# A change to a kernel

A Trainium2 kernel in Tile. Each change is traced through the code before it is run; then its result is given, and at the end why.

## The inputs

From the reference program:

~~~python
D_MODEL = 1024
BATCH = 1
SEQ = 256
DEPTH = 1
CHUNK = 64
D_CONV = D_MODEL
CONV_WIDTH = 31
D_SGU = D_MODEL
SGU_BLOCK = 128
SGU_GROUPS = 8
SGU_GROUP_DIM = D_SGU // SGU_GROUPS
D_IN = 2 * D_CONV + 2 * D_SGU + 2 * D_MODEL
SPLITS = (D_CONV, 2 * D_CONV, 2 * D_CONV + 2 * D_SGU, 2 * D_CONV + 2 * D_SGU + D_MODEL)
N_EXPERTS = 32
TOP_K = 4
D_EXPERT = D_MODEL
SWIGLU_LIMIT = 7.0
SWIGLU_ALPHA = 1.702
MOE_BLOCK = 128
LN_EPS = 1e-5
DEEPNORM_ALPHA = float((2 * DEPTH) ** 0.25)
DEEPNORM_BETA = float((8 * DEPTH) ** -0.25)
RET_WIDTH = D_MODEL
RET_HEADS = 8
RET_HEAD_DIM = RET_WIDTH // RET_HEADS
RET_CHUNK = 128
ROPE_BASE = 10000.0
LRU_WIDTH = D_MODEL
LRU_BLOCKS = 8
LRU_BLOCK_DIM = LRU_WIDTH // LRU_BLOCKS
LRU_C = 8.0
CONV_WIDTH_2 = 4
MIX_WIDTH = RET_WIDTH + LRU_WIDTH
IN_SPLITS = (RET_WIDTH, 2 * RET_WIDTH, 3 * RET_WIDTH, 4 * RET_WIDTH, 4 * RET_WIDTH + LRU_WIDTH)
IN_WIDTH = 4 * RET_WIDTH + 2 * LRU_WIDTH
NORM_EPS = 1e-6
DEPTH_3 = 2
N_MIXERS = 2
def setup_inputs(seed=0):
    out = dict(first_inputs(seed))
    for name, value in second_inputs(seed + 1).items():
        if name != "x":
            out[name + "_2"] = value
    for name, value in third_inputs(seed + 2).items():
        if name != "x":
            out[name + "_3"] = value
    return out
def setup_inputs(seed=0):
    import zlib
    import numpy as np
    out = dict(_drawn_inputs(seed))
    spreads = {}
    factors = {'b_in': 6.262,
     'conv_b': 8.0,
     'ln_a_g': 7.749,
     'ln_a_b': 8.0,
     'b_a': 8.0,
     'ln_v_g': 8.0,
     'ln_v_b': 8.0,
     'b_s': 4.489,
     'b_b': 8.0,
     'b_out': 3.607,
     'b_router': 7.708,
     'b_gu': 5.667,
     'b_dn': 8.0,
     'conv_b_2': 2.85,
     'gate_a_b_2': 33.825,
     'gate_x_b_2': 8.0,
     'gla_norm_3': 5.39,
     'gla_head_gain_3': 37.019,
     's5_norm_3': 48.888,
     's5_lam_re_3': 64.0,
     's5_lam_im_3': 32.232,
     's5_log_dt_3': 32.832,
     's5_b_re_3': 45.808,
     's5_b_im_3': 45.088,
     's5_c_re_3': 44.368,
     's5_c_im_3': 45.592,
     's5_b_glu_3': 59.282,
     'final_norm_3': 30.79}
    for name, (base, spread) in spreads.items():
        noise = np.random.default_rng([zlib.crc32(name.encode()), seed]).standard_normal(out[name].shape)
        drawn = base * np.exp(spread * noise) if base else spread * noise
        out[name] = __import__('jax').numpy.asarray(drawn.astype(out[name].dtype))
    for name, factor in factors.items():
        out[name] = (out[name] * factor).astype(out[name].dtype)
    return out
~~~

## The kernel

This version passes the check below. Parts that the changes do not touch are left out, as marked.

~~~python
import math
from contextlib import ExitStack
import numpy as np
import concourse.bass as bass
import concourse.tile as tile
from concourse import mybir
from concourse.masks import make_identity
F32 = mybir.dt.float32
F32R = mybir.dt.float32r
I32 = mybir.dt.int32
U32 = mybir.dt.uint32
AF = mybir.ActivationFunctionType
# ... lines 13 to 16 left out
P = 128
T = 256
# ... lines 19 to 26 left out
_a, _b, _c = list(range(1, 8)), list(range(8, 16)), list(range(16, 32))
# ... lines 28 to 47 left out
class Stream:
    def __init__(self, K, ctx, name, plan, nw, nh):
        self.K, self.plan, self.nw, self.ahead = K, plan, nw, nh - 1
        self.wp = ctx.enter_context(K.tc.tile_pool(name=f"wp_{name}", bufs=nw, reuse_waits="tile"))
        self.hl = ctx.enter_context(K.tc.tile_pool(name=f"hl_{name}", bufs=nh, reuse_waits="tile"))
        self.tiles, self.used = [], 0
# ... lines 54 to 56 left out
    def load(self):
        K, plan = self.K, self.plan
        while len(self.tiles) < len(plan) and len(self.tiles) < self.used + self.nw:
# ... lines 60 to 62 left out
            for rows, src in srcs:
                shp = [src.shape[i] for i in range(1, len(src.shape))]
# ... lines 65 to 69 left out
                K.nc.sync.dma_start(o, src)
# ... lines 71 to 80 left out
    def split(self):
        K, nc = self.K, self.K.nc
# ... lines 83 to 94 left out
        hi = self.hl.tile([P, 2, 512], F32R, tag="wh", name="wh")
        lo = self.hl.tile([P, 2, 512], F32R, tag="wl", name="wl")
        nc.scalar.activation(hi, w[:, k0:k0 + 2], AF.Copy)
        K.lo_engine().tensor_sub(lo, w[:, k0:k0 + 2], hi.bitcast(F32))
# ... lines 99 to 111 left out
class Kern:
    def __init__(self, tc, I, out):
        self.tc, self.nc, self.I, self.out = tc, tc.nc, I, out
# ... lines 115 to 117 left out
    def tick(self):
        for item in list(self.bg):
# ... lines 120 to 131 left out
    def background(self, gen, n):
        item = (gen, n)
        self.bg.append(item)
        return item
    def setup(self, ctx):
        tc, nc, I = self.tc, self.nc, self.I
        self.cst = ctx.enter_context(tc.tile_pool(name="cst", bufs=1))
        self.sm = ctx.enter_context(tc.tile_pool(name="sm", bufs=2))
        self.dr = ctx.enter_context(tc.tile_pool(name="dr", bufs=1, space=DRAM))
        self.pd = ctx.enter_context(tc.tile_pool(name="pd", bufs=4, space=PSUM))
# ... lines 142 to 159 left out
    def act_pool(self, ctx, name, bufs, nb4=2):
# ... lines 161 to 163 left out
    def a8(self, name, dt=F32, shape=(P, 8, T), bufs=None):
        return self.ap.tile(list(shape), dt, tag="a8", name=name, bufs=self.n8)
    def stream(self, ctx, name, plan, nw, nh):
        self.ws = Stream(self, ctx, name, plan, nw, nh)
# ... lines 168 to 172 left out
        ps = [self.pd.tile([P, 512], F32, tag="pd", name="pt") for _ in range(2)]
# ... lines 174 to 189 left out
        ps = [self.pd.tile([P, 2, T], F32, tag="pd", name="pt") for _ in range(2)]
# ... lines 191 to 219 left out
    def ln_rows(self, src, dst, eps=LN_EPS):
        nc = self.nc
        st = self.sm.tile([P, 2, 6], F32, tag="bst", name="bst")
        for h in range(2):
            nc.vector.bn_stats(st[:, h], src[:, h * 512:(h + 1) * 512])
        mv = self.sm.tile([P, 2], F32, tag="bmv", name="bmv")
        nc.vector.bn_aggr(mv, st.rearrange("p a b -> p (a b)"))
# ... lines 227 to 235 left out
        bufs = {None: self.nb4, "a8": self.n8}.get(tag) if pool is None else None
# ... lines 237 to 242 left out
    def to_T(self, xn, xh, xl, g=None, b=None, nchunk=8, perm=False, keep=None):
        nc = self.nc
        for k in range(0, nchunk, 2):
# ... lines 246 to 249 left out
            for q in range(2):
# ... lines 251 to 258 left out
                if b is None:
                    nc.scalar.activation(oh, pi, AF.Copy, scale=gg)
# ... lines 261 to 264 left out
                else:
                    v = keep[:, kk] if keep is not None else self.ap.tile([P, T], F32, tag="tv", name="tv")
                    nc.vector.tensor_scalar(v, pi, gg, b(kk), op0=ALU.mult, op1=ALU.add)
                    nc.scalar.activation(oh, v, AF.Copy)
                    nc.vector.tensor_sub(ol, v, oh.bitcast(F32))
    def block1(self, ctx):
        nc, I = self.nc, self.I
# ... lines 272 to 283 left out
        self.stream(ctx, "block1", plan, 9, 3)
# ... lines 285 to 306 left out
        xn = self.a8("xn", shape=(P, 2, D))
# ... lines 308 to 310 left out
        for k in range(0, 8, 2):
# ... lines 312 to 315 left out
            nc.scalar.activation(xnT[:, k:k + 2], ps, AF.Copy)
# ... lines 317 to 331 left out
            v = self.ap.tile([P, T], F32, tag="tv", name="tv")
# ... lines 333 to 348 left out
        for n in range(2):
# ... lines 350 to 354 left out
                s = self.ap.tile([P, T], F32, tag="tv", name="sg")
# ... lines 356 to 359 left out
            if n == 0:
                self.lo_cycle = [nc.gpsimd] * 5 + [nc.vector]
                taps = self.background(conv_taps(), 7)
# ... lines 363 to 365 left out
        v = self.a8("v", shape=(P, 2, D))
# ... lines 367 to 388 left out
        def mix():
            for g in range(8):
# ... lines 391 to 393 left out
                t1 = self.ap.tile([P, 2, P], F32, tag="tv", name="tmix")
                bs = bsb[:, g * P:(g + 1) * P]
                nc.vector.tensor_add(t1, ps, bs[:, None, :].to_broadcast([P, 2, P]))
                nc.vector.tensor_mul(t1, t1, u[:, g].rearrange("p (n i) -> p n i", n=2))
                t1f = t1.rearrange("p n i -> p (n i)")
                nc.scalar.activation(ybh[:, g], t1f, AF.Copy)
                nc.vector.tensor_sub(ybl[:, g], t1f, ybh[:, g].bitcast(F32))
                yield
        mixing = self.background(mix(), 1)
# ... lines 403 to 415 left out
        def conv_norm():
# ... lines 417 to 420 left out
            nc.scalar.activation(mean, pm, AF.Copy, scale=1.0 / D)
# ... lines 422 to 431 left out
            for k in range(0, 8, 2):
                nc.vector.tensor_mul(conv[:, k:k + 2], conv[:, k:k + 2], r[:, None, :].to_broadcast([P, 2, T]))
                for kk in (k, k + 1):
                    t1 = self.ap.tile([P, T], F32, tag="tv", name="ya")
                    nc.scalar.activation(t1, conv[:, kk], AF.Silu, scale=self.V("ln_a_g", kk), bias=self.V("ln_a_b", kk))
                    nc.scalar.activation(yah[:, kk], t1, AF.Copy)
                    nc.vector.tensor_sub(yal[:, kk], t1, yah[:, kk].bitcast(F32))
                yield
        norm = self.background(conv_norm(), 1)
# ... lines 441 to 451 left out
        xb = self.a8("xb", shape=(P, 2, D))
# ... lines 453 to 455 left out
        for n in range(2):
            def ev_a(m, ps, n=n):
                c = 4 * n + m
                t1 = self.ap.tile([P, T], F32, tag="tv", name="tm")
                nc.vector.scalar_tensor_tensor(t1, ps, self.V("b_a", c), ga[:, c], op0=ALU.add, op1=ALU.mult)
                nc.gpsimd.tensor_add(t1, t1, gb[:, c])
                nc.scalar.activation(mh[:, c], t1, AF.Copy)
                nc.vector.tensor_sub(ml[:, c], t1, mh[:, c].bitcast(F32))
            self.dense_tr([(yah, yal, 0)], 8, ev_a)
        p1g, p1b = self.rowb("post1_g", eng=nc.sync), self.rowb("post1_b", eng=nc.sync)
        rr = self.a8("rr", shape=(P, 2, D))
# ... lines 467 to 476 left out
    def moe(self, ctx):
        tc, nc, I = self.tc, self.nc, self.I
# ... lines 479 to 491 left out
        for k in range(0, 8, 2):
# ... lines 493 to 496 left out
            nc.scalar.activation(h2T[:, k:k + 2], ps, AF.Copy)
# ... lines 498 to 587 left out
        nc.scalar.activation(AWT, pt, AF.Copy)
# ... lines 589 to 603 left out
        for t in range(2):
            for n in range(2):
                pb = self.px.tile([P, 512], F32, tag="px", name="pb")
                nc.tensor.matmul(pb, AWT[:, 1, t], bdn[:, n * 512:(n + 1) * 512], start=True, stop=True)
                nc.scalar.activation(y[:, t, n * 512:(n + 1) * 512], pb, AF.Copy)
# ... lines 609 to 631 left out
        def gather(r, J):
# ... lines 633 to 638 left out
            for k0 in range(0, 8, per):
# ... lines 640 to 645 left out
                nc.scalar.activation(xg[:, k0:k0 + n, :M], pg, AF.Copy)
# ... lines 647 to 654 left out
            nc.scalar.activation(cT, pt, AF.Copy)
# ... lines 656 to 659 left out
            ps = [self.pd.tile([P, 512], F32, tag="pd", name="pgu") for _ in range(npt)]
# ... lines 661 to 697 left out
        def down_product(J, act, td):
# ... lines 699 to 701 left out
            for h0 in range(0, nh, 4):
# ... lines 703 to 706 left out
                nc.scalar.activation(aT[:, h0:h0 + n], pt, AF.Copy)
# ... lines 708 to 715 left out
        def down(r, J, act, td, cT):
            po = down_product(J, act, td)
            ob = m2.tile([P, 2, 512], F32, tag="act", name="ob", bufs=3)
            for n in range(2):
                nc.scalar.activation(ob[:, n], po[n], AF.Copy)
# ... lines 721 to 784 left out
                    ps = [self.pd.tile([P, 512], F32, tag="pd", name="pgu") for _ in range(4)]
# ... lines 786 to 806 left out
    def split_T(self, src, oh, ol, lo_eng=None):
        nc = self.nc
        nc.scalar.activation(oh, src, AF.Copy)
# ... lines 810 to 817 left out
    def block2(self, ctx):
        tc, nc, I = self.tc, self.nc, self.I
# ... lines 820 to 845 left out
        xn = self.a8("xn", shape=(P, 2, D))
# ... lines 847 to 855 left out
        for n in range(2):
            def ev_x(m, ps, n=n):
                c = 4 * n + m
                nc.scalar.activation(xlp[:, c, 3:3 + T], ps, AF.Copy)
# ... lines 860 to 865 left out
        gw = self.a8("gw", shape=(P, 16, P))
# ... lines 867 to 891 left out
        rec = self.background(recurrence(), 1)
        v = self.a8("v", shape=(P, 2, D))
        for n in range(2):
            def ev_v(t, ps, n=n):
                nc.scalar.activation(v[:, t, n * 512:(n + 1) * 512], ps, AF.Copy)
            self.dense_tok(hs, 8, ev_v)
        qk = []
        for nm in ("qT", "kT"):
            dst = self.a8(nm, shape=(P, 4, 2, T))
            for n in range(2):
                def ev_q(i, ps, n=n, dst=dst):
                    t1 = ap.tile([P, 2, T], F32, tag="rot", name="rot")
                    t2 = ap.tile([P, 2, T], F32, tag="rot", name="rot")
                    nc.vector.tensor_mul(t1, ps, cs)
                    nc.vector.tensor_mul(t2, ps, sc)
                    pr = 2 * n + i
                    nc.vector.tensor_sub(dst[:, pr, 0], t1[:, 0], t1[:, 1])
# ... lines 909 to 912 left out
        self.finish(rec)
        def retention():
            po = None
            for h in range(8):
# ... lines 917 to 925 left out
                st = ap.tile([P, 384], F32, tag="st", name="st", bufs=3)
                nc.vector.tensor_mul(st[:, 0:256], ps[:, 0:256], dec)
                nc.vector.tensor_mul(st[:, 256:384], ps[:, 256:384], dec[:, 0:P])
# ... lines 929 to 931 left out
                nc.tensor.matmul(po[0][:, h % 4], st[:, 0:P], v[:, 0, vh], start=True, stop=True)
                nc.tensor.matmul(po[1][:, h % 4], st[:, P:T], v[:, 0, vh], start=True, stop=False)
                nc.tensor.matmul(po[1][:, h % 4], st[:, 256:384], v[:, 1, vh], start=False, stop=True)
# ... lines 935 to 947 left out
        ret = self.background(retention(), 1)
        ylh, yll = self.a8("ylh", F32R), self.a8("yll", F32R)
        for n in range(2):
            def ev_gl(m, ps, n=n):
                c = 4 * n + m
                t1 = ap.tile([P, T], F32, tag="tv", name="sgl")
                nc.scalar.activation(t1, ps, AF.Silu)
                nc.vector.tensor_mul(t1, t1, xc[:, c])
                self.split_T(t1, ylh[:, c], yll[:, c])
            self.dense_tr(hs, 8, ev_gl)
        self.finish(ret)
        for n in range(2):
            def ev_gr(t, ps, n=n):
                s_ = slice(n * 512, (n + 1) * 512)
                t1 = ap.tile([P, 512], F32, tag="rot", name="sgr")
                nc.scalar.activation(t1, ps, AF.Silu)
                nc.vector.tensor_mul(v[:, t, s_], v[:, t, s_], t1)
# ... lines 965 to 972 left out
        sn = self.a8("sn", shape=(P, 2, D))
# ... lines 974 to 977 left out
    def gla(self, ctx):
        tc, nc, I = self.tc, self.nc, self.I
# ... lines 980 to 984 left out
        xn = self.a8("xn", shape=(P, 2, D))
# ... lines 986 to 988 left out
        wrs = self.a8("wrs", F32R, shape=(P, 2, 8, P))
# ... lines 990 to 1002 left out
        rT = ap.tile([16, T], F32, tag="tv", name="rT")
# ... lines 1004 to 1007 left out
        mn, ab, bc = (ap.tile(list(sh4), F32, tag="g4", name=n_, bufs=6) for n_ in ("mn", "ab", "bc"))
        en, qg, kg = (ap.tile(list(sh4), F32, tag="g4", name=n_, bufs=6) for n_ in ("en", "qg", "kg"))
# ... lines 1010 to 1041 left out
        gates = self.background(gate_chain(), 1)
# ... lines 1043 to 1047 left out
        v = [self.a8(f"v{t}", shape=(P, 2 * D)) for t in range(2)]
        z = [self.a8(f"z{t}", shape=(P, 2 * D)) for t in range(2)]
        for n in range(4):
            def ev_v(t, ps, n=n):
                nc.scalar.activation(v[t][:, n * 512:(n + 1) * 512], ps, AF.Copy)
# ... lines 1053 to 1060 left out
        for t in range(2):
# ... lines 1062 to 1070 left out
            nc.scalar.activation(keT[:, t], pk, AF.Copy)
# ... lines 1072 to 1103 left out
        for n in range(4):
# ... lines 1105 to 1108 left out
            chain = self.background(head(n), 2)
# ... lines 1110 to 1120 left out
    def to_T2(self, z, off, xh, xl, g):
        nc = self.nc
        for k in range(0, 8, 2):
# ... lines 1124 to 1128 left out
            for q in range(2):
# ... lines 1130 to 1133 left out
                nc.scalar.activation(oh, pi, AF.Copy, scale=g(kk))
                nc.vector.scalar_tensor_tensor(ol, pi, g(kk), oh.bitcast(F32), op0=ALU.mult, op1=ALU.subtract)
    def s5_prep(self, pool):
        tc, nc, I = self.tc, self.nc, self.I
# ... lines 1138 to 1144 left out
        self.s5_n8 = self.cst.tile([P, 16, 2, 4], F32, name="s5_n8")
        pt_ = lambda shape, name, tag=None: pp.tile(shape, F32, name=name, **({"tag": tag} if tag else {}))
# ... lines 1147 to 1160 left out
        dt, lr, li, er, kq, r, s1, s2_, co, t1 = (w[:, i] for i in range(10))
# ... lines 1162 to 1181 left out
        V.tensor_scalar(t1, co, -2.0, 1.0, op0=ALU.mult, op1=ALU.add)
        V.tensor_mul(pw[:, 1, 0], er, t1)
        V.tensor_mul(pw[:, 1, 1], er, s1)
        V.tensor_mul(t1, er, co)
        V.tensor_scalar(s2_, er, -1.0, None, op0=ALU.add)
        V.scalar_tensor_tensor(s2_, t1, -2.0, s2_, op0=ALU.mult, op1=ALU.add)
        yield
        V.tensor_mul(den, lre, lre)
        V.tensor_mul(t1, lim, lim)
        V.tensor_add(den, den, t1)
        V.reciprocal(den, den)
        V.tensor_mul(cr, s2_, lre)
        V.tensor_mul(t1, pw[:, 1, 1], lim)
        V.tensor_add(cr, cr, t1)
# ... lines 1196 to 1198 left out
        V.tensor_mul(t1, s2_, lim)
        V.tensor_sub(ci, ci, t1)
        V.tensor_mul(ci, ci, den)
        yield
        ta, tb = lr, li
        for o in range(2, 9):
            a, b = o // 2, o - o // 2
            V.tensor_mul(ta, pw[:, a, 0], pw[:, b, 0])
            V.tensor_mul(tb, pw[:, a, 1], pw[:, b, 1])
            V.tensor_sub(pw[:, o, 0], ta, tb)
            V.tensor_mul(ta, pw[:, a, 0], pw[:, b, 1])
            V.tensor_mul(tb, pw[:, a, 1], pw[:, b, 0])
            V.tensor_add(pw[:, o, 1], ta, tb)
            yield
        V.tensor_scalar(pw[:, :, 2], pw[:, :, 1], -1.0, None, op0=ALU.mult)
        p8 = lambda c: pw[:, 8, c].rearrange("p (q m) -> p m q", q=4)
        for dst, c0, c1 in ((self.s5_l8, 0, 0), (self.s5_n8, 2, 1)):
            G.tensor_copy(dst[:, :, 0], p8(c0))
            G.tensor_copy(dst[:, :, 1], p8(c1))
        yield
        def step(i):
            q, b = divmod(i, 4)
            ms = slice(16 * q + 4 * b, 16 * q + 4 * b + 4)
            bc = pp.tile([P, 4, 4, 16], F32, tag="bc", name="bc", bufs=2)
            nc.sync.dma_start(bc, I["s5_bc"][i])
            br, bi, ce, cf = (bc[:, j] for j in range(4))
            Bb = pt_([P, 2, 4, 16], "Bb")
            bt = pt_([P, 4, 16], "bt")
            wide = lambda a_: a_[:, ms, None].to_broadcast([P, 4, 16])
            for o, (a0, a1, op) in enumerate((((br, cr), (bi, ci), ALU.subtract), ((bi, cr), (br, ci), ALU.add))):
                V.tensor_mul(Bb[:, o], a0[0], wide(a0[1]))
                V.tensor_mul(bt, a1[0], wide(a1[1]))
                V.tensor_tensor(Bb[:, o], Bb[:, o], bt, op=op)
            bk = blk[i % 2]
            for g2 in range(2):
                rows = slice(64 * g2, 64 * g2 + 64)
                V.tensor_copy(bk[rows, :, :, 16 * g2:16 * g2 + 16], Bb[rows].rearrange("p c r i -> p r c i"))
            yield
            def expand(dst, x0, x1, m0, neg):
                t_ = pt_([P, 4, 8, 16], "et", "et")
                xb = lambda x: x[:, :, None, :].to_broadcast([P, 4, 8, 16])
                pb = lambda c: pw[:, m0:m0 + 8, c, ms].rearrange("p j r -> p r j")[:, :, :, None].to_broadcast([P, 4, 8, 16])
                for c, (c0, c1, op) in enumerate(((0, 1, ALU.subtract), (2, 0, ALU.subtract) if neg else (1, 0, ALU.add))):
                    o = dst[:, :, c].rearrange("p r (j i) -> p r j i", i=16)
                    G.tensor_tensor(t_, xb(x1), pb(c1), op=ALU.mult)
                    G.tensor_tensor(o, xb(x0), pb(c0), op=ALU.mult)
                    G.tensor_tensor(o, o, t_, op=op)
                    yield
            bl = pt_([P, 4, 2, P], "bl", "bl")
            yield from expand(bl, Bb[:, 0], Bb[:, 1], 1, False)
            bo = pt_([P, 4, 2, 2, 64], "bo")
            for r0 in range(0, 4, 2):
                pt = self.px.tile([P, 2, 2, P], F32, tag="px", name="pbl")
                for k in range(4):
                    nc.tensor.transpose(pt[:, k // 2, k % 2], bl[:, r0 + k // 2, k % 2], self.ident)
                for k in range(2):
                    nc.scalar.activation(bo[:, r0 + k].rearrange("p g c n -> p c g n"),
                                         pt[:, k].rearrange("p c (g n) -> p c g n", g=2), AF.Copy)
            nc.sync.dma_start(self.Bd[b, q // 2, :, q % 2], bo.rearrange("p r g c n -> p (r g) (c n)"))
            yield
            cm = pt_([P, 4, 2, P], "cm")
            yield from expand(cm, ce, cf, 0, True)
            for g2 in range(2):
                for c in range(2):
                    nc.sync.dma_start(self.Cd[b, q // 2, 64 * c:64 * c + 64, q % 2, g2:8:2], cm[64 * g2:64 * g2 + 64, :, c])
            pk = self.px.tile([P, P], F32, tag="px", name="pkt")
            for r in range(4):
                for c in range(2):
                    nc.tensor.matmul(pk[32 * r:32 * r + 32], bk[:, r, c], cm[:, r, c], start=c == 0, stop=c == 1)
            kt = ks[i % 2]
            nc.scalar.activation(kt[:, 7:15].rearrange("p t i -> p (t i)"), pk, AF.Copy)
            V.tensor_add(kt[:, 7], kt[:, 7], dd[:, i])
            nc.sync.dma_start(self.Kd[b, q].rearrange("g i t o -> (g i) (t o)"), kt.rearrange("p t i -> p (t i)"))
            yield
        for i in range(16):
            yield from step(i)
    def plan_s5(self):
        I = self.I
        def taps(b, h):
            return [(slice(16 * jr, 16 * jr + 16),
                     bass.AP(tensor=self.Kd.tensor, offset=self.Kd.offset + (32 * b + 16 * h) * 3840 + 16 * jr,
                             ap=[[240, 16], [3840, 16], [1, P]])) for jr in range(8)]
        bd = lambda b: [("r", self.Bd[b, h]) for h in range(2)]
# ... lines 1282 to 1288 stand in the diff
        tc, nc, I = self.tc, self.nc, self.I
# ... lines 1290 to 1296 stand in the diff
        ws.prime()
        hx = b16("hx", F32R, shape=(P, 2, 8, T))
        hh, hl = hx[:, 0], hx[:, 1]
        self.to_T(xn, hh, hl, g=lambda k: self.V("s5_norm", k))
        hs = [(hh, hl, 0)]
        vv = b16("vv", shape=(P, 32, 8, 16))
        for q in range(4):
            def ev_u(t, ps, q=q):
                for jl in range(4):
                    jr = 7 - (4 * t + jl)
                    o = vv[32 * q:32 * q + 32, :, jr]
                    i_ = ps[32 * jl:32 * jl + 32].rearrange("p (g i) -> p g i", i=16)
                    if jl % 2:
                        nc.vector.tensor_copy(o, i_)
                    else:
                        nc.scalar.activation(o, i_, AF.Copy)
            self.dense_tok(hs, 8, ev_u)
        U = b16("U", shape=(P, 32, P))
        for g0 in range(0, 32, 4):
            pt = self.px.tile([P, 4, P], F32, tag="px", name="pu")
            for i in range(4):
                nc.tensor.transpose(pt[:, i], vv[:, g0 + i].rearrange("p j i -> p (j i)"), self.ident)
            if g0 % 8:
                nc.vector.tensor_copy(U[:, g0:g0 + 4], pt)
            else:
                nc.scalar.activation(U[:, g0:g0 + 4], pt, AF.Copy)
        zr = b16("zr", shape=(P, 16, 2, P))
        for b in range(4):
            bm = [t_.rearrange("p (q g m) -> p q g m", q=2, g=8) for t_ in ws.raws(2)]
            for r0 in range(0, 4, 2):
                pz = self.pd.tile([P, 2, 2, 2, 64], F32, tag="pd", name="pz")
                for r in range(2):
                    for g2 in range(2):
                        g = 2 * (r0 + r) + g2
                        for q in range(4):
                            nc.tensor.matmul(pz[32 * q:32 * q + 32, r, :, g2], U[:, 8 * b + g, 32 * q:32 * q + 32],
                                             bm[q // 2][:, q % 2, g], start=True, stop=True)
                o = zr[:, 4 * b + r0:4 * b + r0 + 2].rearrange("p r c m -> p (r c m)")
                i_ = pz.rearrange("p r c g n -> p (r c g n)")
                if r0:
                    nc.vector.tensor_copy(o, i_)
                else:
                    nc.scalar.activation(o, i_, AF.Copy)
        zin = b16("zin", shape=(P, 32, P))
        for m0 in range(0, 16, 2):
            pt = self.px.tile([P, 4, 4, 32], F32, tag="px", name="pzt")
            for i in range(4):
                nc.tensor.transpose(pt[:, i].rearrange("p q n -> p (q n)"), zr[:, m0 + i // 2, i % 2], self.ident)
            o = zin[:, :, 8 * m0:8 * m0 + 16].rearrange("p n (a q) -> p a q n", q=4)
            if m0 % 4:
# ... lines 1347 to 1387 stand in the diff
            t_ = [a_.rearrange("p (q g m) -> p q g m", q=2, g=8) for a_ in ws.raws(4)]
            cm, wm = t_[:2], t_[2:]
            Y = ap.tile([P, 8, 8, 16], F32, tag="Y", name="Y", bufs=2)
            for g0 in range(0, 8, 4):
                py = self.px.tile([P, 4, P], F32, tag="px", name="py")
                for i in range(4):
                    g = g0 + i
                    for q in range(4):
                        nc.tensor.matmul(py[32 * q:32 * q + 32, i], U[:, 8 * b + g, 32 * q:32 * q + 32],
                                         wm[q // 2][:, q % 2, g], start=True, stop=False)
                    for q in range(4):
                        nc.tensor.matmul(py[32 * q:32 * q + 32, i], st2[:, 8 * b + g, q], cm[q // 2][:, q % 2, g],
                                         start=False, stop=True)
                nc.vector.tensor_copy(Y[:, :, g0:g0 + 4], py.rearrange("p g (j i) -> p j g i", i=16))
            for j0 in range(0, 8, 4):
                pt = self.px.tile([P, 4, P], F32, tag="px", name="pyt")
                for j in range(4):
                    nc.tensor.transpose(pt[:, j], Y[:, j0 + j].rearrange("p g i -> p (g i)"), self.ident)
                dst = yT[:, 4 * b:4 * b + 4, 32 * j0:32 * j0 + P].rearrange("p q (j n) -> p j q n", n=32)
                nc.scalar.activation(dst, pt.rearrange("p j (q n) -> p j q n", n=32), AF.Gelu_apprx_tanh)
            s_ = slice(4 * b, 4 * b + 4)
# ... lines 1409 to 1420 stand in the diff
            def ev_g(m, ps, n=n):
# ... lines 1422 to 1429 stand in the diff
        self.nc.sync.dma_start(fg, bass.AP(tensor=I["rows"].tensor, offset=I["rows"][ROWS.index("final_norm")].offset,
                                           ap=[[0, P], [1, D]]))
        for n in range(2):
            def ev_o(t, ps, n=n):
                s_ = slice(n * 512, (n + 1) * 512)
                nc.vector.tensor_add(x[:, t, s_], ps, x[:, t, s_])
            self.dense_tok([(y3h, y3l, 0), (y3h, y3l, 8)], 16, ev_o)
        sn = b16("sn", shape=(P, 2, D))
        for t in range(2):
            self.rms_rows(x[:, t], sn[:, t])
            nc.vector.tensor_mul(x[:, t], sn[:, t], fg)
            dst = bass.AP(tensor=self.out.tensor, offset=self.out.offset + 4 * t * D, ap=[[D, 4], [8 * D, 32], [1, D]])
            nc.sync.dma_start(dst, x[:, t])
    def rsqrt_wide(self, ps, scale, eps_tile):
        nc = self.nc
        v = self.ap.tile([P, T], F32, tag="tv", name="rw_v")
        nc.vector.tensor_scalar(v, ps, scale, LN_EPS, op0=ALU.mult, op1=ALU.add)
        s = self.ap.tile([P, T], F32, tag="tv", name="rw_s")
        nc.scalar.activation(s, v, AF.Sqrt)
        r = self.ap.tile([P, T], F32, tag="rw", name="rw_r", bufs=1)
        nc.vector.reciprocal(r, s)
        nc.vector.tensor_mul(s, r, r)
        nc.vector.tensor_mul(s, s, v)
        nc.vector.tensor_scalar(s, s, -0.5, 1.5, op0=ALU.mult, op1=ALU.add)
        nc.vector.tensor_mul(r, r, s)
        return r
def tile512(w):
    K, N = w.shape
    a = w.reshape(K // 1024, 8, P, N // 512, 512).transpose(3, 0, 2, 1, 4)
    return np.ascontiguousarray(a if K > 1024 else a[:, 0])
def layout(i):
    f = {k: np.asarray(v) for k, v in i.items()}
    z = {}
    col = lambda v: v.reshape(-1, P).T
    parts = dict(c=col(f["c"][0]), b_in=col(f["b_in"][0]), conv_w=col(f["conv_w"][0].reshape(-1)),
                 conv_b=col(f["conv_b"][0]), ln_a_g=col(f["ln_a_g"][0]), ln_a_b=col(f["ln_a_b"][0]),
                 b_a=col(f["b_a"][0]), b_b=col(f["b_b"][0]), norm_in_g=col(f["norm_in_g_2"]),
                 conv_w_2=col(f["conv_w_2"].reshape(-1)), conv_b_2=col(f["conv_b_2"]),
                 gate_a_b=col(f["gate_a_b_2"].reshape(-1)), gate_x_b=col(f["gate_x_b_2"].reshape(-1)),
                 lru_lambda=col(f["lru_lambda_2"]), gla_norm=col(f["gla_norm_3"][0]),
                 b_gate=col(f["gla_b_gate_3"][0]), head_gain=np.tile(col(f["gla_head_gain_3"][0]), (1, 4)),
                 s5_norm=col(f["s5_norm_3"][0]), b_glu=col(f["s5_b_glu_3"][0]))
    z["pv"] = np.ascontiguousarray(np.concatenate([parts[n] for n in PV], 1))
    rows = dict(b_v=f["b_in"][0, 3072:4096], ln_v_g=f["ln_v_g"][0], ln_v_b=f["ln_v_b"][0], b_out=f["b_out"][0],
                post1_g=f["post1_g"][0], post1_b=f["post1_b"][0], post2_g=f["post2_g"][0],
                post2_b=f["post2_b"][0], norm_out_g=f["norm_out_g_2"], final_norm=f["final_norm_3"],
                b_s=f["b_s"][0].reshape(-1))
    z["rows"] = np.stack([rows[n] for n in ROWS])
    z["x"] = f["x"][0]
    z["b_mod"] = f["b_mod"][0].reshape(12, 512)
    z["w_mod"] = np.ascontiguousarray(f["w_mod"][0].reshape(8, P, 3, 2048).transpose(2, 0, 1, 3))
    for n in ("w_in", "w_a", "w_b", "w_out"):
        z[n] = tile512(f[n][0])
    z["w_router"] = np.ascontiguousarray(f["w_router"][0].reshape(8, P, NE).transpose(1, 0, 2))
    z["b_router"] = f["b_router"]
    z["w_gu"] = np.ascontiguousarray(f["w_gu"][0].reshape(NE, 4, 2, P, 2 * D).transpose(0, 1, 3, 2, 4))
    z["w_dn"] = np.ascontiguousarray(f["w_dn"][0].reshape(NE, 2, 4, P, D).transpose(0, 1, 3, 2, 4))
    z["b_gu"], z["b_dn"] = f["b_gu"][0], f["b_dn"][0]
    w = f["w_in_2"]
    def pairs(a):
        return a.reshape(D, 4, 2, 2, 64).transpose(0, 1, 3, 2, 4).reshape(D, D)
    z["w_in_2"] = tile512(np.concatenate(
        [w[:, 4096:5120], pairs(w[:, 0:1024]), pairs(w[:, 1024:2048]), w[:, 2048:4096], w[:, 5120:6144]], 1))
    z["w_out_2"] = tile512(f["w_out_2"])
    z["gate_w"] = np.ascontiguousarray(
        np.concatenate([f["gate_a_w_2"], f["gate_x_w_2"]], 0).transpose(1, 0, 2))
    inv = np.float32(10000.0) ** (-np.arange(0, P, 2, dtype=np.float32) / np.float32(P))
    ang = (np.arange(T, dtype=np.float32)[None, :] * inv.astype(np.float32)[:, None]).astype(np.float64)
    z["cossin"] = np.ascontiguousarray(np.tile(np.stack([np.cos(ang), np.sin(ang)], 1), (2, 1, 1)).astype(np.float32))
    rel = np.arange(T)[None, :] - np.arange(P)[:, None]
    lg = np.log1p(-np.exp2(-5.0 - np.arange(8)))
    z["decay"] = np.ascontiguousarray((np.where(rel >= 0, np.exp(np.maximum(rel, 0)[None] * lg[:, None, None]), 0.0)
                                       * P ** -0.5).transpose(1, 0, 2).astype(np.float32))
    w = f["gla_w_in_3"][0]
    z["gla_w_in"] = tile512(w[:, :5120])
    wr = np.zeros((D, P), np.float32)
    wr[:, :16] = w[:, 5120:]
    z["gla_w_r"] = np.ascontiguousarray(wr.reshape(8, P, P).transpose(1, 0, 2))
    z["gla_w_gate_up"] = f["gla_w_gate_up_3"][0]
    z["gla_w_out"] = tile512(f["gla_w_out_3"][0])
    s_, c_ = np.arange(P)[:, None], np.arange(P)[None, :]
    z["gla_mask"] = ((s_ <= c_) & (s_ // 64 == c_ // 64)).astype(np.int32)
    z["s5_w_in"] = tile512(f["s5_w_in_3"][0])
    wg = f["s5_w_glu_3"][0].reshape(4, 4, P, 2 * D).transpose(1, 0, 2, 3).reshape(2 * D, 2 * D)
    z["s5_w_glu"] = tile512(wg)
    z["s5_w_out"] = tile512(f["s5_w_out_3"][0])
    pl = lambda a: a.reshape(64, 2, 64, *a.shape[2:]).transpose(1, 2, 0, *range(3, a.ndim + 1)).reshape(P, 64, *a.shape[2:])
    ldt = np.ascontiguousarray(np.broadcast_to(f["s5_log_dt_3"][0][:, None], (P, 64)))
    z["s5_lam"] = np.ascontiguousarray(np.stack([pl(f["s5_lam_re_3"][0]), pl(f["s5_lam_im_3"][0]), pl(ldt)], 1))
    bc = np.stack([pl(f["s5_b_re_3"][0]), pl(f["s5_b_im_3"][0])]
                  + [pl(f[n][0].transpose(0, 2, 1)) for n in ("s5_c_re_3", "s5_c_im_3")], 1)
    z["s5_bc"] = np.ascontiguousarray(bc.reshape(P, 4, 16, 4, 16).transpose(2, 0, 1, 3, 4))
    dd = np.zeros((8, 16, 16, 16), np.float32)
    d = f["s5_d_3"][0].reshape(16, 8, 16)
    for i_ in range(16):
        dd[:, i_, :, i_] = d[:, :, i_].T
    z["s5_dd"] = dd.reshape(P, 16, 16)
    z["wsT"] = np.ascontiguousarray(f["w_s"][0].transpose(2, 0, 1))
    return z
def build(tc, I, out):
    with ExitStack() as ctx:
        K = Kern(tc, I, out)
        K.setup(ctx)
        with ExitStack() as c2:
            K.act_pool(c2, "block1", 8, 3)
            K.block1(c2)
        with ExitStack() as c2:
            K.weight_pool(c2, "moe", 6)
            K.moe(c2)
        with ExitStack() as c2:
            K.stream(c2, "block2", K.plan_block2() + K.plan_gla(), 5, 3)
            prep = K.background(K.s5_prep(c2.enter_context(tc.tile_pool(name="s5p", bufs=1, reuse_waits="tile"))), 1)
            with ExitStack() as c3:
                K.act_pool(c3, "block2", 8, 0)
                K.block2(c3)
            with ExitStack() as c3:
                K.act_pool(c3, "gla", 6, 1)
# ... lines 1547 to 1553 stand in the diff
    import concourse.bacc as bacc
    from concourse.bass_utils import run_bass_kernel_spmd
    arrays = {f"in_{n}": a for n, a in layout(inputs).items()}
    nc = bacc.Bacc("TRN2", target_bir_lowering=False, num_devices=1)
    I = {n[3:]: nc.dram_tensor(n, a.shape, mybir.dt.from_np(a.dtype), kind="ExternalInput").ap()
         for n, a in arrays.items()}
    out = nc.dram_tensor("out", (T, D), F32, kind="ExternalOutput").ap()
    with tile.TileContext(nc) as tc:
        build(tc, I, out)
    r = run_bass_kernel_spmd(nc, [arrays], core_ids=[0])
    return np.asarray(r.results[0]["out"]).reshape(1, T, D)
~~~

## The check

Each version is built for the chip and then run in the instruction-level simulator with its race detector on. The run must end, and the outputs must be finite and agree with the reference within bounds. A version can fail by a data race, a semaphore race, a deadlock, NaN or inf, wrong values, a read of memory that it has not written, or a refusal by the build. The simulator fills memory that was never written with NaN and refuses most reads of bytes that still belong to an earlier tile. Tile gives a tile its slot at its first write; tiles of one tag take their slots in the order in which the code first writes them, while other ready work may be reordered; a deadlock over slots is found when the kernel is built. The race detector takes semaphore waits and drains, with what follows from them, as order. Queue order serves between TensorE's matmuls and transposes, except in the row-tile case below; on another engine it does not order a compute instruction's write after an earlier compute instruction's read, whatever the distance. It also counts as data races, when nothing orders them, two engines on one PSUM bank and 32-partition quadrant, reads included; two matmuls from different row tiles of one tiling mode into one bank and quadrant; and two Pool instructions in which different Q7 cores both read or both write the same 16 partitions, the cores being counted from each operand's start partition. A wait on an engine's compute instruction covers its earlier compute instructions. Most reads of SBUF or PSUM bytes last written under another tensor's name are refused, padding included.

## Change 1, to the kernel above

~~~diff
--- before.py
+++ after.py
@@ -1282,7 +1282,7 @@
         cd = lambda b: [("r", self.Cd[b, h]) for h in range(2)] + [("r", lambda h=h: taps(b, h)) for h in range(2)]
         u, z = (lambda n: dense(I["s5_w_in"], n)), (lambda n: dense(I["s5_w_in"], 4 + n))
         wg, wo = I["s5_w_glu"], I["s5_w_out"]
-        return (u(0) + u(1) + u(2) + u(3) + bd(0) + bd(1) + bd(2) + bd(3) + z(0) + z(1) + cd(0) + z(2) + cd(1) + z(3)
+        return (u(0) + u(1) + u(2) + u(3) + bd(0) + bd(1) + bd(2) + bd(3) + z(0) + z(1) + z(2) + cd(0) + z(3) + cd(1)
                 + cd(2) + cd(3) + dense(wg, *((n, h) for n in range(4) for h in range(2)))
                 + dense(wo, *((n, h) for n in range(2) for h in range(2))))
     def s5(self, ctx):
@@ -1290,7 +1290,7 @@
         x = self.xres
         ap = self.ap
         ws = self.ws
-        b16 = lambda name, dt=F32, shape=(P, 16, T): ap.tile(list(shape), dt, tag="a16", name=name, bufs=6)
+        b16 = lambda name, dt=F32, shape=(P, 16, T): ap.tile(list(shape), dt, tag="a16", name=name, bufs=5)
         xn = b16("xn", shape=(P, 2, D))
         for t in range(2):
             self.rms_rows(x[:, t], xn[:, t])
@@ -1347,41 +1347,42 @@
                 nc.vector.tensor_copy(o, pt)
             else:
                 nc.scalar.activation(o, pt, AF.Copy)
-        st = b16("st", shape=(P, 32, P))
-        stv = st.rearrange("p n (m c q) -> p n m c q", c=2, q=4)
-        nc.gpsimd.memset(st[:, 0], 0.0)
+        zv = zin.rearrange("p n (m c q) -> p n m c q", c=2, q=4)
+        st2 = b16("st2", shape=(P, 32, 4, 32))
+        nc.gpsimd.memset(st2[:, :, :, 0], 0.0)
         l8 = self.s5_l8.rearrange("p m c q -> p (m c q)")
         def chunks():
-            for n in range(31):
+            for n in range(1, 31):
                 ta = self.sm.tile([P, P], F32, tag="ta", name="ta")
                 tb = self.sm.tile([P, 16, 2, 4], F32, tag="tb", name="tb")
-                nc.vector.tensor_mul(tb[:, :, 0], stv[:, n, :, 1], self.s5_n8[:, :, 0])
-                nc.vector.tensor_mul(tb[:, :, 1], stv[:, n, :, 0], self.s5_n8[:, :, 1])
-                nc.vector.tensor_mul(ta, st[:, n], l8)
-                nc.vector.tensor_add(ta, ta, zin[:, n])
-                nc.vector.tensor_add(st[:, n + 1], ta, tb.rearrange("p m c q -> p (m c q)"))
+                nc.vector.tensor_mul(ta, zin[:, n - 1], l8)
+                nc.vector.tensor_mul(tb[:, :, 0], zv[:, n - 1, :, 1], self.s5_n8[:, :, 0])
+                nc.vector.tensor_mul(tb[:, :, 1], zv[:, n - 1, :, 0], self.s5_n8[:, :, 1])
+                nc.vector.tensor_add(zin[:, n], zin[:, n], ta)
+                nc.vector.tensor_add(zin[:, n], zin[:, n], tb.rearrange("p m c q -> p (m c q)"))
+                if n % 6 == 0:
+                    for g2 in range(2):
+                        for c in range(2):
+                            o = st2[64 * c:64 * c + 64, g2::2, :, n - 5:n + 1]
+                            i_ = zv[64 * g2:64 * g2 + 64, n - 6:n, :, c].rearrange("p n m q -> p m q n")
+                            nc.scalar.activation(o, i_, AF.Copy)
                 yield
+            for g2 in range(2):
+                for c in range(2):
+                    o = st2[64 * c:64 * c + 64, g2::2, :, 31]
+                    (nc.vector if c else nc.gpsimd).tensor_copy(o, zv[64 * g2:64 * g2 + 64, 30, :, c])
         zs = b16("zs")
         def gate(n):
             def ev_z(m, ps):
                 nc.scalar.activation(zs[:, 4 * n + m], ps, AF.Silu)
             self.dense_tr(hs, 8, ev_z)
         self.lo_cycle = [nc.gpsimd]
-        rec = self.background(chunks(), 4)
+        rec = self.background(chunks(), 3)
         gate(0)
         gate(1)
+        gate(2)
         self.finish(rec)
         self.lo_cycle = [nc.vector]
-        st2 = b16("st2", shape=(P, 32, 4, 32))
-        for b in range(4):
-            for g2 in range(2):
-                for c in range(2):
-                    o = st2[64 * c:64 * c + 64, 8 * b + g2:8 * b + 8:2]
-                    i_ = stv[64 * g2:64 * g2 + 64, :, 4 * b:4 * b + 4, c].rearrange("p n m q -> p m q n")
-                    if c:
-                        nc.vector.tensor_copy(o, i_)
-                    else:
-                        nc.scalar.activation(o, i_, AF.Copy)
         yT = b16("yT")
         yh, yl = b16("yh", F32R), b16("yl", F32R)
         def outputs(b):
@@ -1409,12 +1410,13 @@
             nc.scalar.activation(yh[:, s_], yT[:, s_], AF.Copy)
             nc.vector.tensor_sub(yl[:, s_], yT[:, s_], yh[:, s_].bitcast(F32))
         outputs(0)
-        gate(2)
+        gate(3)
         outputs(1)
-        gate(3)
         outputs(2)
         outputs(3)
         ws.prime()
+        for b in range(4):
+            nc.gpsimd.tensor_mul(zs[:, b:16:4], zs[:, b:16:4], yT[:, 4 * b:4 * b + 4])
         ys = [(yh, yl, 0), (yh, yl, 8)]
         y3h, y3l = b16("y3h", F32R), b16("y3l", F32R)
         for n in range(4):
@@ -1422,8 +1424,7 @@
                 c = 4 * n + m
                 t1 = ap.tile([P, T], F32, tag="tv", name="sg")
                 nc.scalar.activation(t1, ps, AF.Sigmoid, bias=self.V("b_glu", c))
-                nc.vector.tensor_mul(t1, t1, yT[:, 4 * m + n])
-                nc.gpsimd.tensor_mul(t1, t1, zs[:, c])
+                nc.vector.tensor_mul(t1, t1, zs[:, c])
                 self.split_T(t1, y3h[:, c], y3l[:, c])
             self.dense_tr(ys, 16, ev_g)
         fg = b16("fg", shape=(P, D))
@@ -1547,7 +1548,7 @@
                 K.gla(c3)
             K.finish(prep)
         with ExitStack() as c2:
-            K.stream(c2, "s5", K.plan_s5(), 7, 3)
+            K.stream(c2, "s5", K.plan_s5(), 9, 3)
             K.act_pool(c2, "s5", 0, 0)
             K.s5(c2)
 def kernel(**inputs):
~~~

### Trace

1. Hunks in order.
 - `plan_s5`: the order becomes z(0), z(1), z(2), cd(0), z(3), cd(1), cd(2), cd(3).
 - `b16`: tag `a16` goes from 6 slots to 5, each 16 KiB per partition.
 - Recurrence: tile `st` is gone and the state is built in `zin` in place. `st2` is allocated earlier, its column 0 is memset, and six-column copies on ScalarE fill it during the loop. Column 31 is copied on VectorE (c=1) and GpSimd (c=0).
 - `background(chunks(), 3)` replaces 4, `gate(2)` moves before `finish(rec)`, and the old `st2` copy block goes.
 - Outputs: `gate(3)` follows `outputs(0)`. Four Pool multiplies fold `yT` into `zs`.
 - `ev_g`: one VectorE multiply by `zs[:, c]`.
 - `build`: stream "s5" goes from 7 to 9 weight slots.

2. Stream order against use. Consumption is gate 0, 1, 2, then outputs(0), gate(3), outputs(1), (2), (3). Each `outputs` takes `ws.raws(4)`, matching cd's two `Cd` and two tap entries. The new plan lists exactly that order, so no tile is taken for another.

3. Space. A raw tile viewed as `(q g m)` with q=2, g=8 and m=128 holds 2048 floats, 8192 bytes. Two more make +16384 bytes, and one `a16` slot less is 16*256*4 = 16384 bytes. The net change is zero.

4. Recurrence arithmetic. Formerly st[0]=0 and st[n+1] = A·st[n] + zin[n]. Now zin[n] += A·zin[n-1], so the new zin[n] is the old st[n+1]; zin[0] already equals st[1]. Trip n=1 reads zin[0] and updates zin[1]. Trip n=30 reads zin[29] and updates zin[30]. `tb` takes component 1 times `s5_n8[:, :, 0]` into component 0, as before. The association of the adds stays the same: zin and the `l8` product first, then `tb`.

5. Filling of `st2`. The wanted content is st2[..., k] = old st[k] = new zin[k-1]. At n=6, `n - 5:n + 1` is columns 1..6 and `n - 6:n` is zin 0..5, all final. At n=18 the columns are 13..18 from zin 12..17. At n=30 they are 25..30 from zin 24..29. The closing copies put zin[30] in column 31, and the memset covers column 0. Row `g2::2` places m at g2+2m; the old 8b+g2+2(m-4b) is the same number. Both sides have shape (64, 16, 4, 6), with three free dimensions. Both c halves and both parities are written, so `st2[:, 8 * b + g, q]` reads no unwritten byte.

6. Slots of `a16` with five. Is there a cycle? At the recurrence the live tiles are hx, U, zin, st2 and zs, exactly five. `yT` takes zin's slot after the last chunk copies. `yh`, first written in `outputs(0)`, then faces hx, U, st2, zs and yT. It needs hx, whose last reads are in `gate(3)`, written later. `yl` then needs U or st2, freed after the matmuls of `outputs(3)`.

7. Does that block? `gate(3)` writes `zs`, already placed, and reads hx and weights. The matmuls and transposes of outputs 1 to 3 and the copies up to `yT` read U and st2, and write `Y`, px tiles and `yT` slices; none of these reads yh or yl. Ready work may pass the waiting writes. The earlier version needed the same in smaller measure: its `yl` waited on hx with `gate(3)` written after `outputs(1)`. Weight tiles are released by splits and matmuls, not by yl. Afterwards zs, yh, yl, y3h and y3l are five, and fg and sn follow releases. No cycle appears in the printed lines.

8. The folded product. c = 4n+m used `yT[:, 4 * m + n]`. For b=m, `zs[:, b:16:4]` is c = b, b+4, b+8, b+12, against yT 4b..4b+3, that is n=0..3. The pairing is right for b=0 and b=3 alike. All four gates precede these multiplies, and Tile tracks the reads. `ev_g` then gives sigmoid·(zs·yT).

9. Waits that left with the removed block. The old copies followed `finish(rec)` and read `st`; the new ones read `zin` behind the VectorE adds through tracked dependencies. ScalarE reads zin 0..5 while VectorE writes zin[7] onward, which are different bytes.

10. The new Pool copies: `o = st2[64 * c:64 * c + 64, g2::2, :, 31]` and `(nc.vector if c else nc.gpsimd).tensor_copy(o, zv[64 * g2:64 * g2 + 64, 30, :, c])`. For c=0 the output starts at partition 0. With g2=0 the input also starts at 0, so cores 0..3 read 0..63. With g2=1 the input starts at 64, so core 0 reads 64..79, and so on to core 3 with 112..127. Writes stay with cores 0..3 on 0..63, the cores the memset used there, so the write side is clean.

11. Which other Pool instruction reads 64..127? `self.lo_cycle = [nc.gpsimd]` sends the splits of gates 0 to 2 to Pool: `K.lo_engine().tensor_sub(lo, w[:, k0:k0 + 2], hi.bitcast(F32))` spans 128 partitions, so core 4 reads 64..79. Core 0 in the g2=1 copy and core 4 in a split thus both read the same 16 partitions. The check counts that as a race where no wait orders them. As the Trainium skill's GPSIMD page says, consecutive Pool instructions are no barrier between the Q7 cores.

12. Does a wait close it? The copy waits on VectorE's add into zin[30]. That chain reads zin, `l8`, `s5_n8`, ta and tb, and none of these comes from a gate split. PE consumes the split's `lo`, and ScalarE consumes the gate's PSUM, but VectorE waits on neither in this loop. No data links the split with the copy, since the bytes differ, so a dependency by bytes gives no wait. Later Pool multiplies are ordered through matmul, Gelu and yT, so only the gate splits stay exposed. Whether the builder adds a wait of its own for Pool cores is not visible.

13. Weighing. Arithmetic, slot count, space and stream order close. The one open item is the g2=1 Pool copy against the Pool splits, which no printed dependency orders. It would be expected on any schedule with a split near the copy. The likeliest first failure is a data race reported there; if the detector requires common bytes, or the builder orders such pairs, the version would pass.

Verdict before the run: it fails with a data race (chance of passing: 46 in 100).

### Result

The version passed the check.

## Why change 1 passed

A near version deadlocked:

~~~text
DeadlockException: Deadlock detected!
Tile y3l_14278 (needed by I-14518, InstTensorTensor from kernel.py::810) is waiting for a slot of tag 'a16' of pool 'ap_s5' (bufs=5); all of that tag's slots are held by y3h_14277, yT_13743, yh_13744, yl_13745, zs_13117.
Tile sg_14771 (needed by I-14772, InstActivation from kernel.py::1424) is waiting for a slot of tag 'tv' of pool 'ap_s5' (bufs=4); all of that tag's slots are held by sg_14513, sg_14519, sg_14525, sg_14531.
Tile pt_15053 (needed by I-15059, InstMatmult from kernel.py::200) is waiting for a slot of tag 'pd' of pool 'pd' (bufs=4); all of that tag's slots are held by pt_14537, pt_14538, pt_14795, pt_14796.
[cut]
~~~

From that version to this one:

~~~diff
--- before.py
+++ after.py
@@ -1416,4 +1416,6 @@
         outputs(3)
         ws.prime()
+        for b in range(4):
+            nc.gpsimd.tensor_mul(zs[:, b:16:4], zs[:, b:16:4], yT[:, 4 * b:4 * b + 4])
         ys = [(yh, yl, 0), (yh, yl, 8)]
         y3h, y3l = b16("y3h", F32R), b16("y3l", F32R)
@@ -1423,6 +1425,5 @@
                 t1 = ap.tile([P, T], F32, tag="tv", name="sg")
                 nc.scalar.activation(t1, ps, AF.Sigmoid, bias=self.V("b_glu", c))
-                nc.vector.tensor_mul(t1, t1, yT[:, 4 * m + n])
-                nc.gpsimd.tensor_mul(t1, t1, zs[:, c])
+                nc.vector.tensor_mul(t1, t1, zs[:, c])
                 self.split_T(t1, y3h[:, c], y3l[:, c])
             self.dense_tr(ys, 16, ev_g)
~~~

The easiest break was the cut to `bufs=5` on tag `a16`. In the GLU phase zs, yh, yl, y3h and y3l are all needed together, which is exactly five, so yT must already be released.

The near version still had `nc.vector.tensor_mul(t1, t1, yT[:, 4 * m + n])` inside `ev_g`. Its message lists the holders: y3h_14277, yT_13743, yh_13744, yl_13745, zs_13117. y3l_14278 is refused at I-14518, likely the subtraction in `split_T`. The stuck splits keep the four `tv` slots (sg_14513 to sg_14531), so sg_14771 cannot be written and the pd tiles stay held. Later `ev_g` calls, which hold the remaining yT reads, cannot run, and yT is never released.

Here `nc.gpsimd.tensor_mul(zs[:, b:16:4], zs[:, b:16:4], yT[:, 4 * b:4 * b + 4])` makes the last reads of yT before y3h or y3l is written, and `ev_g` reads only `zs[:, c]`. Once those four multiplies and the earlier reads of yT end, its slot is free. The kernel before the change had the same yT read but six slots: zs, yT, yh, yl, y3h, y3l.

The deciding rule, that a tile keeps its slot until its readers are done, is shown by the message. The deadlock was found at build, so no program reached a chip.

The trace in hindsight. Step 13 went wrong in weighing these words of step 12, true in themselves, as ground enough to expect a race: "No data links the split with the copy, since the bytes differ, so a dependency by bytes gives no wait." The core counts in steps 10 and 11 are right, and the hazard is real on trn2. What was weighed is a wait from bytes shared by the split and the copy or from the VectorE chain, while a wait that the builder adds of its own for Pool cores was only left open; a wait taken for other data also covers earlier instructions. The run reported no race; which wait orders the pair is not settled by the pass. The printed lines supported an open question rather than a forecast of a data race.

Step 7 passed the real hazard in half a sentence: "Afterwards zs, yh, yl, y3h and y3l are five." It never asked which line releases yT, and step 8 checked the fold only for its product. Counting slots with the removed `ev_g` read kept gives six tiles for five slots, which shows why the Pool multiplies are there. The step's count itself is right.

To carry over. When a change cuts a tag's `bufs`, list the tiles live in each later phase and find the last read of each one that must leave; a read left inside a loop that also first writes new tiles of that tag can close a slot cycle.
